# A change to a kernel

A Trainium2 kernel in Tile. Each change is traced through the code before it is run; then its result is given, and at the end why.

## The inputs

From the reference program:

~~~python
D_MODEL = 1024
BATCH = 1
SEQ = 256
DEPTH = 2
DEC_BATCH = 8
DEC_SEQ = 8
PAST_LEN = 2048
PAGE_SIZE = 128
MIX_W = D_MODEL
SSM_W = MIX_W // 2
SSM_P = 16
SSM_G = SSM_W // SSM_P
SSM_N = 64
ATTN_W = MIX_W - SSM_W
HEAD_DIM = 64
N_HEADS = ATTN_W // HEAD_DIM
N_KV = 2
GRP = N_HEADS // N_KV
KV_W = N_KV * HEAD_DIM
IN_W = SSM_W + ATTN_W + 2 * KV_W
WINDOW = 128
D_FF = 2816
PLE_DIM = 256
EPS = 1e-6
NEG_INF = -1e30
DT_MIN = 1e-3
DT_MAX = 1e-1
kernel_name = 'hymba_s5_swa_sink_macaron_step'
F32 = jnp.float32
_drawn_inputs = setup_inputs
def setup_inputs(seed: int = 0) -> dict:
    key = jax.random.key(seed)
    ks = iter(jax.random.split(key, 48))
    def nrm(shape, scale=1.0):
        return jax.random.normal(next(ks), shape, F32) * scale
    def gain(shape):
        return 1.0 + nrm(shape, 0.05)
    L = DEPTH
    inp = {}
    inp['x_prompt'] = nrm((BATCH, SEQ, D_MODEL))
    inp['x_sample'] = nrm((DEC_BATCH, DEC_SEQ, D_MODEL))
    inp['cache_k'] = nrm((L, DEC_BATCH, WINDOW, N_KV, HEAD_DIM))
    inp['cache_v'] = nrm((L, DEC_BATCH, WINDOW, N_KV, HEAD_DIM))
    inp['state_ssm_re'] = nrm((L, DEC_BATCH, SSM_G, SSM_N), 0.5)
    inp['state_ssm_im'] = nrm((L, DEC_BATCH, SSM_G, SSM_N), 0.5)
    inp['p_prompt'] = nrm((L, BATCH, SEQ, PLE_DIM))
    inp['p_sample'] = nrm((L, DEC_BATCH, DEC_SEQ, PLE_DIM))
    inp['ffn1_norm'] = gain((L, D_MODEL))
    inp['ffn1_w_gate'] = nrm((L, D_MODEL, D_FF), D_MODEL ** -0.5)
    inp['ffn1_w_up'] = nrm((L, D_MODEL, D_FF), D_MODEL ** -0.5)
    inp['ffn1_w_down'] = nrm((L, D_FF, D_MODEL), D_FF ** -0.5)
    inp['mix_norm'] = gain((L, D_MODEL))
    inp['w_in'] = nrm((L, D_MODEL, IN_W), D_MODEL ** -0.5)
    inp['ssm_lam_re'] = -0.5 + nrm((L, SSM_G, SSM_N), 0.01)
    inp['ssm_lam_im'] = jnp.pi * jnp.arange(SSM_N, dtype=F32) + nrm((L, SSM_G, SSM_N), 0.01)
    inp['ssm_log_dt'] = jax.random.uniform(next(ks), (L, SSM_G), F32, math.log(DT_MIN), math.log(DT_MAX))
    inp['ssm_b_re'] = nrm((L, SSM_G, SSM_N, SSM_P), (2 * SSM_P) ** -0.5)
    inp['ssm_b_im'] = nrm((L, SSM_G, SSM_N, SSM_P), (2 * SSM_P) ** -0.5)
    inp['ssm_c_re'] = nrm((L, SSM_G, SSM_P, SSM_N), (2 * SSM_N) ** -0.5)
    inp['ssm_c_im'] = nrm((L, SSM_G, SSM_P, SSM_N), (2 * SSM_N) ** -0.5)
    inp['ssm_d'] = nrm((L, SSM_W))
    inp['ssm_w_glu'] = nrm((L, SSM_W, SSM_W), SSM_W ** -0.5)
    inp['ssm_out_norm'] = gain((L, SSM_W))
    inp['attn_sinks'] = nrm((L, N_HEADS), 0.5)
    inp['attn_out_norm'] = gain((L, ATTN_W))
    inp['w_out'] = nrm((L, MIX_W, D_MODEL), MIX_W ** -0.5)
    inp['ffn2_norm'] = gain((L, D_MODEL))
    inp['ffn2_w_gate'] = nrm((L, D_MODEL, D_FF), D_MODEL ** -0.5)
    inp['ffn2_w_up'] = nrm((L, D_MODEL, D_FF), D_MODEL ** -0.5)
    inp['ffn2_w_down'] = nrm((L, D_FF, D_MODEL), D_FF ** -0.5)
    inp['ple_norm'] = gain((L, D_MODEL))
    inp['ple_w_gate'] = nrm((L, D_MODEL, D_MODEL), D_MODEL ** -0.5)
    inp['ple_w_proj'] = nrm((L, PLE_DIM, D_MODEL), PLE_DIM ** -0.5)
    inp['final_norm'] = gain((D_MODEL,))
    return inp
def setup_inputs(seed=0):
    import zlib
    import numpy as np
    out = dict(_drawn_inputs(seed))
    spreads = {}
    factors = {'ssm_lam_re': 17.569, 'attn_sinks': 3.283, 'ffn2_norm': 3.256, 'ple_norm': 32.742}
    for name, (base, spread) in spreads.items():
        noise = np.random.default_rng([zlib.crc32(name.encode()), seed]).standard_normal(out[name].shape)
        drawn = base * np.exp(spread * noise) if base else spread * noise
        out[name] = __import__('jax').numpy.asarray(drawn.astype(out[name].dtype))
    for name, factor in factors.items():
        out[name] = (out[name] * factor).astype(out[name].dtype)
    return out
~~~

## The kernel

This version passes the check below. Parts that the changes do not touch are left out, as marked.

~~~python
import math
from contextlib import ExitStack, nullcontext
import numpy as np
import concourse.bass as bass
import concourse.mybir as mybir
from concourse._compat import with_exitstack
from concourse.masks import make_identity
F32 = mybir.dt.float32
F32R = mybir.dt.float32r
AF = mybir.ActivationFunctionType
OP = mybir.AluOpType
AX = mybir.AxisListType
PSUM = bass.MemoryType.PSUM
DRAM = bass.MemoryType.DRAM
L = 2
P = 128
T = 320
TP = 256
D = 1024
KD = 8
FF = 22
HALVES = ((0, 12), (12, 22))
EPS = 1e-6
NC = 40
G = 32
NPRM = 44
SN = 107
STAT = (0, 107, 213)
PF = 2
WB = 4
MIXSEQ = 'w0 q0 p2 p3 u p8 e p9 v p4 i0 s0 p5 i1 r0 t0 s1 f0 x p6 i2 r1 w1 m0 f1 s2 p7 i3 r2 t1 m1 y0 f2 s3 z0 r3 y0 t2 m2 f3 z1 y0 w2 y1 m3 s4 z2 y1 f4 s5 y1 t3 w3 z3 m4 f5 y2 y2 z4 y2 y3 m5 y3 y3 a z5 z6 g0 g1 A0 n z7 A1 A2 S0 S1 S2 A3 S3'
ABUFS = {"s": 2, "p": 2, "qs": 1, "kc": 1, "vc": 1, "sx": 2, "pj": 1}
PBUFS = {"pa": 2, "pt": 3, "pc": 2, "po": 1}
KCUT = 7
NB = 32
NWARM = 14
LATER = 18
FAFTER = (5, 3, 4)
MAFTER = 2
PAFTER = 1
WTAG = ('pt', 'pt', 'pc', 'pc', 'po', 'pt', 'pc', 'pc')
@with_exitstack
def hybrid_step_kernel(ctx: ExitStack, tc, I, O):
    nc = tc.nc
    V, S, PE, PO = nc.vector, nc.scalar, nc.tensor, nc.gpsimd
    cpool = ctx.enter_context(tc.tile_pool(name="const", bufs=1))
    xpool = ctx.enter_context(tc.tile_pool(name="xres", bufs=1))
    wpool = ctx.enter_context(tc.tile_pool(name="wts", bufs=3))
    big = ctx.enter_context(tc.tile_pool(name="big", bufs=10))
    tab = ctx.enter_context(tc.tile_pool(name="tab", bufs=5))
    aux = ctx.enter_context(tc.tile_pool(name="aux", bufs=1))
    sm = ctx.enter_context(tc.tile_pool(name="small", bufs=1))
    pp_ = ctx.enter_context(tc.tile_pool(name="psum", bufs=1, space=PSUM))
    dram = ctx.enter_context(tc.tile_pool(name="scr", bufs=1, space=DRAM))
    uid = [0]
    def nm(s):
        uid[0] += 1
        return f"{s}_{uid[0]}"
    def bigt(shape, dt=F32):
        return big.tile(shape, dt, name=nm("big"), tag="big")
    def auxt(tag, shape):
        return aux.tile(shape, F32, name=nm(tag), tag=tag, bufs=ABUFS[tag])
    def pst(tag):
        return pp_.tile([P, 512], F32, name=nm(tag), tag=tag, bufs=PBUFS[tag])
    def pct():
        return pst("pc")[:, :T]
    def cp(out, in_):
        S.activation(out, in_, AF.Copy)
    xa = xpool.tile([P, 8, T], F32, name="xa")
    x = [xa[:, m, :] for m in range(8)]
    prm = cpool.tile([P, L * NPRM + 8], F32, name="prm")
    first = [wpool.tile([P, 1024], F32, name=nm("wr"), tag="wr", bufs=4) for _ in range(2)]
# ... lines 73 to 77 left out
        for raw, src in zip(first, firstw):
            headdma.append(nc.sync.dma_start(raw[:, 256 * q : 256 * q + 256],
                                             src[:, 256 * q : 256 * q + 256]).ins)
    zf = sm.tile([P, T], F32, name="zf", tag="ft", bufs=3)
    V.memset(zf, 0.0)
    zr_ = sm.tile([P, T], F32R, name="zr", tag="ft", bufs=3)
# ... lines 84 to 87 left out
    ident = cpool.tile([P, P], F32, name="ident")
    make_identity(nc, ident)
    ones = cpool.tile([P, 1], F32, name="ones")
    PO.memset(ones, 1.0)
    mhalf = cpool.tile([SN, 3], F32, name="mhalf")
    PO.memset(mhalf, -0.5)
    econ = cpool.tile([P, G], F32, name="econ")
    PO.memset(econ, math.e)
    maskp = cpool.tile([P, 384], F32, name="maskp")
    masks = cpool.tile([P, 384], F32, name="masks")
    sinkp = cpool.tile([P, L, 8], F32, name="sinkp")
    sinks = cpool.tile([P, L], F32, name="sinks")
    warm = cpool.tile([P, 1], F32, name="warm")
    S.activation(warm, ones, AF.Copy)
    GF1, GMIX, GF2, GPLE, GSSM, GATT, GDD = 0, 8, 16, 24, 32, 36, 40
    def gcol(l, off, m):
        c = l * NPRM + off + m
        return prm[:, c : c + 1]
# ... lines 106 to 135 left out
    lastdma = []
    def step(side):
        if side is not None:
            with tc.issue_after(lastwl[-1]), tc.issue_after(lastpool[-1]), tc.issue_after(lastdma[-1]):
                next(side, None)
    def wsplit(h, lo, raw, c):
        S.activation(h[:, c], raw[:, c], AF.Copy)
        lastwl.append(V.tensor_tensor(lo[:, c], raw[:, c], h[:, c].bitcast(F32),
                                      op=OP.subtract).ins)
    def wfetch():
        nxt = next(wsrc, None)
        if nxt is None:
            return
        src, n = nxt
        raw = wpool.tile([P, 1024], F32, name=nm("wr"), tag="wr", bufs=4)
        lastdma.append(nc.sync.dma_start(raw[:, :n], src).ins)
        h = wpool.tile([P, 1024], F32R, name=nm("wh"), tag="wh", bufs=WB)
        lo = wpool.tile([P, 1024], F32R, name=nm("wl"), tag="wl", bufs=WB)
        wsplit(h, lo, raw, slice(0, n))
        wready.append((h, lo))
    def wtake():
        while len(wready) < PF + 1:
            k = len(wready)
            wfetch()
            if len(wready) == k:
                break
        return wready.pop(0)
    waiting, held = [], []
    def mm3(ps, h, lo, off, pairs, start, stop):
        n = len(pairs)
        for k, (xh, xl) in enumerate(pairs):
            c = slice((off + k) * P, (off + k + 1) * P)
            with tc.issue_after(held[0]) if held else nullcontext():
                PE.matmul(ps, h[:, c], xh, start=start and k == 0, stop=False)
                PE.matmul(ps, h[:, c], xl, start=False, stop=False)
                mm = PE.matmul(ps, lo[:, c], xh, start=False, stop=stop and k == n - 1)
            if held:
                held[1] -= 3
# ... lines 174 to 180 left out
    class Norm:
        def __init__(self, nb, gain, split=True, pre=1.0):
            self.nb, self.gain, self.split, self.pre = nb, gain, split, pre
            self.acc = None
            self.sums = []
            self.h, self.l = [], []
        def add(self, m, src):
            if self.split:
                self.cut(m, src)
            self.stat(src, last=not self.split and m == self.nb - 1)
        def stat(self, src, mul=None, add=None, last=False):
            first = self.acc is None
            if first:
                self.acc = sm.tile([P, T], F32, name=nm("acc"), tag="acc", bufs=2)
            sq = self.acc if first else sm.tile([P, T], F32, name=nm("sq"), tag="sq", bufs=2)
            if mul is None:
                S.activation(sq, src, AF.Square, scale=self.pre)
            else:
                mul.tensor_tensor(sq, src, src, op=OP.mult)
            if last:
                self.sums.append(sq)
            elif not first:
                (add or V).tensor_tensor(self.acc, self.acc, sq, op=OP.add)
        def cut(self, m, src, scaled=None):
            if m % 4 == 0:
                self.h.append(bigt([P, 4, T], F32R))
                self.l.append(bigt([P, 4, T], F32R))
            h, lo = self.h[m // 4][:, m % 4, :], self.l[m // 4][:, m % 4, :]
            g = self.gain(m)
            if scaled is None:
                S.activation(h, src, AF.Copy, scale=g)
                V.scalar_tensor_tensor(lo, src, g, h.bitcast(F32), op0=OP.mult, op1=OP.subtract)
            else:
                V.scalar_tensor_tensor(src, src, g, scaled, op0=OP.mult, op1=OP.mult)
                S.activation(h, src, AF.Copy)
                V.tensor_tensor(lo, src, h.bitcast(F32), op=OP.subtract)
        def pairs(self):
            return [
                (self.h[m // 4][:, m % 4, :], self.l[m // 4][:, m % 4, :])
                for m in range(self.nb)
            ]
        def finish(self, then=None, hold=0):
            ps = pst("pa")
            for c, t0 in enumerate(STAT):
                sums = [self.acc] + self.sums
                for i, a in enumerate(sums):
                    mm = PE.matmul(ps[:SN, c : c + 1], a[:, t0 : t0 + SN], ones, start=i == 0,
                              stop=i == len(sums) - 1)
            ms = sm.tile([SN, 3], F32, name=nm("ms"), tag="ms", bufs=2)
            V.tensor_scalar(ms, ps[:SN, :3], 1.0 / (self.nb * P), EPS, op0=OP.mult, op1=OP.add)
            r4 = sm.tile([SN, 3], F32, name=nm("r4"), tag="r4", bufs=2)
            lastpool.append(PO.tensor_tensor(r4, ms, mhalf, op=OP.pow).ins)
            if then is None:
                return self.spread(r4)
            def later():
                pr = self.spread(r4)
                r = sm.tile([P, T], F32, name=nm("r"), tag="r", bufs=2)
                if self.pre == 1.0:
                    V.tensor_copy(r, pr)
                else:
                    V.tensor_scalar(r, pr, self.pre, None, op0=OP.mult)
                then(r)
            waiting.append([hold or LATER, later])
            if hold:
                held[:] = [mm.ins, hold]
        def spread(self, r4):
            pr = pst("pa")
            for c, t0 in enumerate(STAT):
                PE.transpose(pr[:, t0 : t0 + SN], r4[:, c : c + 1].to_broadcast([SN, P]),
                             ident[:SN, :SN])
            return pr[:, :T]
    def ffn(l, idx, pre, post, side=None, after=3, head=False):
# ... lines 253 to 255 left out
        def got(v):
            nonlocal r
            r = v
        if after < 5:
            S.activation(warm, pre.acc[:, 0:1], AF.Silu)
        for hi_, (m0, m1) in enumerate(HALVES):
            at = []
            def act(m, pg, pu):
                t = sm.tile([P, T], F32, name=nm("ft"), tag="ft", bufs=3)
                V.tensor_tensor(t, pg, r, op=OP.mult)
                S.activation(t, t, AF.Silu)
                a = sm.tile([P, T], F32, name=nm("fa"), tag="fa", bufs=2)
                V.tensor_tensor(a, pu, t, op=OP.mult)
                if (m - m0) % 2 == 0:
                    at.append(bigt([P, 2, 2, T], F32R))
                h, lo = at[-1][:, m % 2, 0, :], at[-1][:, m % 2, 1, :]
                S.activation(h, a, AF.Copy)
                V.tensor_tensor(lo, a, h.bitcast(F32), op=OP.subtract)
                step(side)
# ... lines 275 to 307 left out
            for mo in range(8):
# ... lines 309 to 313 left out
                t = sm.tile([P, T], F32, name=nm("fd"), tag="ft", bufs=3)
# ... lines 315 to 319 left out
    wb_d = [dram.tile([4, P, 1024], F32, name=f"wbd{l}") for l in range(L)]
    wc_d = [dram.tile([4, P, 1024], F32, name=f"wcd{l}") for l in range(L)]
    kt_d = [dram.tile([512, 240], F32, name=f"ktd{l}") for l in range(L)]
    tt_d = [dram.tile([P, 4096], F32, name=f"ttd{l}") for l in range(L)]
    gtab = []
    TWO_PI = 2.0 * math.pi
# ... lines 326 to 328 left out
    MAGIC = 12582912.0
    def st(name, shape=(P, G), bufs=1):
        return sm.tile(list(shape), F32, name=nm(name), tag=name, bufs=bufs)
    def cmul(orr, oi, ar, ai, br, bi, shape):
        t1 = st("cm1", (P, 4, G))
        t2 = st("cm2", (P, 4, G))
        n = shape[1]
        V.tensor_tensor(t1[:, :n], ar, br, op=OP.mult)
        V.tensor_tensor(t2[:, :n], ai, bi, op=OP.mult)
        V.tensor_tensor(orr, t1[:, :n], t2[:, :n], op=OP.subtract)
        t3 = st("cm3", (P, 4, G))
        t4 = st("cm4", (P, 4, G))
        V.tensor_tensor(t3[:, :n], ar, bi, op=OP.mult)
        V.tensor_tensor(t4[:, :n], ai, br, op=OP.mult)
        V.tensor_tensor(oi, t3[:, :n], t4[:, :n], op=OP.add)
    def powers(pr, pi):
        PO.memset(pr[:, 0, :], 1.0)
        PO.memset(pi[:, 0, :], 0.0)
        for m in (1, 2, 4):
            shp = [P, m, G]
            cmul(pr[:, m + 1 : 2 * m + 1, :], pi[:, m + 1 : 2 * m + 1, :],
                 pr[:, m : m + 1, :].to_broadcast(shp), pi[:, m : m + 1, :].to_broadcast(shp),
                 pr[:, 1 : m + 1, :], pi[:, 1 : m + 1, :], shp)
    def prep(l):
        yield
        lam = st("lam", (P, 3, G))
        nc.sync.dma_start(lam, I["lam"][l])
        lr, li, ld = lam[:, 0], lam[:, 1], lam[:, 2]
        bt = auxt("kc", [P, 2, G, 16])
        nc.sync.dma_start(bt, I["bt"][l])
        ct = auxt("vc", [P, 2, G, 16])
        nc.sync.dma_start(ct, I["ct"][l])
        pr, pi = st("pwr", (P, 9, G)), st("pwi", (P, 9, G))
        dt = st("dt")
        PO.tensor_tensor(dt, econ, ld, op=OP.pow)
        zr, zi = st("zr"), st("zi")
        PO.tensor_tensor(zr, lr, dt, op=OP.mult)
        PO.tensor_tensor(zi, li, dt, op=OP.mult)
        er = st("er")
        PO.tensor_tensor(er, econ, zr, op=OP.pow)
        yield
        if l == 0:
            zt = auxt("sx", [P, 4, 112])
# ... lines 372 to 385 left out
        V.tensor_scalar(zi, zi, 0.5, None, op0=OP.mult)
        h2 = st("h2")
        V.tensor_tensor(h2, zi, zi, op=OP.mult)
# ... lines 389 to 393 left out
        V.scalar_tensor_tensor(sn, sn, 1.0, zi, op0=OP.add, op1=OP.mult)
# ... lines 395 to 397 left out
        V.tensor_scalar(cs, cs, 1.0, None, op0=OP.add)
        t = st("pt")
        V.tensor_tensor(t, sn, sn, op=OP.mult)
# ... lines 401 to 404 left out
        V.scalar_tensor_tensor(us, sn, 2.0, cs, op0=OP.mult, op1=OP.mult)
# ... lines 406 to 425 left out
        V.tensor_tensor(t, uc, uc, op=OP.mult)
        V.tensor_tensor(er, us, us, op=OP.mult)
        V.tensor_tensor(t, t, er, op=OP.add)
# ... lines 429 to 450 left out
        am = st("am")
        V.tensor_scalar(am, pr[:, 1, :], -1.0, None, op0=OP.add)
        den, d2 = st("den"), st("d2")
        V.tensor_tensor(den, lr, lr, op=OP.mult)
        V.tensor_tensor(d2, li, li, op=OP.mult)
        V.tensor_tensor(den, den, d2, op=OP.add)
        V.reciprocal(den, den)
        qr, qi, q2 = st("qr"), st("qi"), st("q2")
        V.tensor_tensor(qr, am, lr, op=OP.mult)
        V.tensor_tensor(q2, pi[:, 1, :], li, op=OP.mult)
        V.tensor_tensor(qr, qr, q2, op=OP.add)
        V.tensor_tensor(qr, qr, den, op=OP.mult)
        V.tensor_tensor(qi, pi[:, 1, :], lr, op=OP.mult)
        V.tensor_tensor(q2, am, li, op=OP.mult)
        V.tensor_tensor(qi, qi, q2, op=OP.subtract)
        V.tensor_tensor(qi, qi, den, op=OP.mult)
        shb = [P, G, 16]
        bb = auxt("sx", [P, 2, G, 16])
        tb = auxt("s", [P, G, 16])
        qrb, qib = qr.unsqueeze(2).to_broadcast(shb), qi.unsqueeze(2).to_broadcast(shb)
        V.tensor_tensor(bb[:, 0], bt[:, 0], qrb, op=OP.mult)
        V.tensor_tensor(tb, bt[:, 1], qib, op=OP.mult)
        V.tensor_tensor(bb[:, 0], bb[:, 0], tb, op=OP.subtract)
        V.tensor_tensor(bb[:, 1], bt[:, 1], qrb, op=OP.mult)
        V.tensor_tensor(tb, bt[:, 0], qib, op=OP.mult)
        V.tensor_tensor(bb[:, 1], bb[:, 1], tb, op=OP.add)
        qb = auxt("sx", [P, 1088])
        bst = qb[:, 0:512].rearrange("p (g c) -> p g c", c=16)
        V.tensor_copy(bst[0:64], bb[0:64, 0])
        V.tensor_copy(bst[64:128], bb[64:128, 1])
        yield
        q = qb[:, 512:1088].rearrange("p (t k g) -> p t k g", t=2, k=9)
        prr, pir = st("prr", (P, 8, G)), st("pir", (P, 8, G))
        for k in range(8):
            cp(prr[:, 7 - k], pr[:, k])
            cp(pir[:, 7 - k], pi[:, k])
        V.tensor_copy(q[0:64, 0, 0:8], prr[0:64])
        V.tensor_copy(q[64:128, 0, 0:8], pir[64:128])
        V.tensor_scalar(q[0:64, 1, 0:8], pir[0:64], -1.0, None, op0=OP.mult)
        V.tensor_copy(q[64:128, 1, 0:8], prr[64:128])
        yield
        for gb in range(4):
            es = []
            for hf in range(2):
                gs = slice(gb * 8 + hf * 4, gb * 8 + hf * 4 + 4)
                e = auxt("s", [P, 4, 8, 16])
                e2 = auxt("p", [P, 4, 8, 16])
                sh = [P, 4, 8, 16]
                for i, o in ((0, e), (1, e2)):
                    V.tensor_tensor(
                        o,
                        q[:, i, 0:8, gs].rearrange("p k g -> p g k").unsqueeze(3).to_broadcast(sh),
                        bb[:, i, gs, :].unsqueeze(2).to_broadcast(sh), op=OP.mult)
                V.tensor_tensor(e, e, e2, op=OP.add)
                es.append(e)
            yield
            for hf in range(2):
                wst = auxt("p", [P, 4, P])
                pw = pst("pa")
                for g in range(4):
                    PE.transpose(pw[:, g * P : (g + 1) * P],
                                 es[hf][:, g].rearrange("p k q -> p (k q)"), ident)
                cp(wst, pw.rearrange("p (g c) -> p g c", g=4))
                nc.sync.dma_start(wb_d[l][gb][:, hf * 512 : hf * 512 + 512],
                                  wst.rearrange("p g c -> p (g c)"))
            yield
        qc = q
        V.tensor_copy(qc[0:64, 0], pr[0:64])
        V.tensor_scalar(qc[64:128, 0], pi[64:128], -1.0, None, op0=OP.mult)
        V.tensor_scalar(qc[0:64, 1], pi[0:64], -1.0, None, op0=OP.mult)
        V.tensor_scalar(qc[64:128, 1], pr[64:128], -1.0, None, op0=OP.mult)
        ktd = kt_d[l][:, 112:].rearrange("(p b q j) c -> j b p q c", b=2, q=4, j=4)
        pk = None
        for gb in range(4):
            cas = []
            for hf in range(2):
                gs = slice(gb * 8 + hf * 4, gb * 8 + hf * 4 + 4)
                ca = auxt("s", [P, 4, 9, 16])
                c2 = auxt("p", [P, 4, 9, 16])
                sh = [P, 4, 9, 16]
                for i, o in ((0, ca), (1, c2)):
                    V.tensor_tensor(
# ... lines 533 to 551 left out
            if gb % 2 == 1:
                if gb == 1:
                    kt2 = auxt("kc", [P, 2, 512])
                kt = kt2[:, gb // 2]
                cp(kt, pk)
                for j in range(4):
                    p0 = j * 32 + (j % 2) * 16
                    nc.sync.dma_start(ktd[j, gb // 2],
                                      kt[p0 : p0 + 16].rearrange("p (q c) -> p q c", c=P))
            yield
        src = kt_d[l].rearrange("(p g) c -> p g c", g=G)
        for i in range(8):
            dst = tt_d[l][i * 16 : i * 16 + 16, :].rearrange("p (g c) -> p g c", c=P)
            PO.dma_start(dst, src[:, :, (7 - i) * 16 : (7 - i) * 16 + P])
            if i % 4 == 3:
                yield
    def mix(l, pre, post):
        xs = pre.pairs()
        rr = []
        pend = []
        groups = [0]
        tabs = {}
        ud = dram.tile([4 * P, 8, NC], F32, name=f"ud{l}")
        def load(kind, gb):
            t = tabs[kind, gb] = tab.tile([P, 8, P], F32, name=nm(kind), tag="tab")
            src = {"wb": wb_d[l][gb], "wc": wc_d[l][gb], "tt": tt_d[l][:, gb * 1024 : (gb + 1) * 1024]}
            nc.sync.dma_start(t.rearrange("p g c -> p (g c)"), src[kind])
        for gb in range(4):
            load("wb", gb)
        u2 = bigt([P, 4, 8, NC])
        U = bigt([P, G, NC])
        Vt = bigt([P, G, NC])
        qT = bigt([P, 4, T])
        kv = []
        def proj(m):
            h, lo = wtake()
            ps = pct() if m in (0, 1, 4, 5, 6, 7) else pst("pt")[:, :T]
            mm3(ps, h, lo, 0, xs, True, True)
            pend.append((m, ps))
            groups[0] += 1
            if groups[0] == MAFTER:
                pre.finish(rr.append)
            drain()
        def proj2(m):
            w = [wtake(), wtake()]
            ps = [pct(), pct()]
            for k0, k1 in ((0, KCUT), (KCUT, 8)):
                for p, (wh, wl) in zip(ps, w):
                    mm3(p, wh, wl, k0, xs[k0:k1], k0 == 0, k1 == 8)
            pend.extend(((m, ps[0]), (m + 1, ps[1])))
            groups[0] += 2
            if groups[0] == MAFTER:
                pre.finish(rr.append)
            drain()
        def drain(need=None):
            if need is not None and not rr and any(m == need for m, _ in pend):
                waiting.pop(0)[1]()
            while rr and pend:
                evac(*pend.pop(0))
        def evac(m, ps):
            r = rr[0]
            if m < 4:
                V.tensor_tensor(u2[:, m].rearrange("p j c -> p c j"),
                                ps.rearrange("p (c j) -> p c j", j=8),
                                r.rearrange("p (c j) -> p c j", j=8), op=OP.mult)
            elif m < 8:
                V.tensor_tensor(qT[:, m - 4, :], ps, r, op=OP.mult)
            else:
                t = sm.tile([P, T], F32, name=nm("kv"), tag=f"kv{m}", bufs=1)
                V.tensor_tensor(t, ps, r, op=OP.mult)
                PO.dma_start(O["kvT"][l, m - 8], t)
                kv.append(t)
        behind = []
        def shuffle(k):
            for gb in range(4):
                drain(gb)
                nc.sync.dma_start(ud[gb * P : gb * P + P], u2[:, gb])
            src = ud.rearrange("(g p) j c -> j p g c", p=16)
            for j in range(8):
                nc.sync.dma_start(U[j * 16 : j * 16 + 16], src[j])
        def chunk_in(gb):
            pv = pst("pa")
            for g in range(8):
                for e in range(0, P, 64):
                    mm = PE.matmul(pv[e : e + 64, g * NC : (g + 1) * NC],
                                   tabs["wb", gb][:, g, e : e + 64], U[:, gb * 8 + g, :],
                                   start=True, stop=True)
            behind[:] = [mm.ins]
            cp(Vt[:, gb * 8 : gb * 8 + 8, :], pv[:, : 8 * NC].rearrange("p (g c) -> p g c", g=8))
        gr, gi, ect, est, dec = gtab[l]
        H = bigt([P, G, NC])
        fin = st("fin", (P, G, 9))
        h0 = st("h0", (P, G, 8))
        nc.sync.dma_start(h0, I["h0"][l])
        PO.memset(H[:, :, 0:1], 0.0)
        S.activation(H[:, :, NB:NC], h0, AF.Copy)
        def rotate(gb):
            gs = slice(gb * 8, gb * 8 + 8)
            v = Vt[:, gs, 0:NB]
            c, z = ect[:, gs], est[:, gs]
            tg = auxt("s", [P, 3, 8, NB])
            t, w, g = tg[:, 0], tg[:, 1], tg[:, 2]
            def turn(src):
                V.tensor_tensor(t, src, c, op=OP.mult)
                V.tensor_tensor(w[0:64], src[64:128], z[64:128], op=OP.mult)
                V.tensor_tensor(w[64:128], src[0:64], z[0:64], op=OP.mult)
            turn(v)
            V.tensor_tensor(t, t, w, op=OP.subtract)
            V.tensor_tensor_scan(g.rearrange("p g c -> p (g c)"),
                                 dec[:, gs].rearrange("p g c -> p (g c)"),
                                 t.rearrange("p g c -> p (g c)"), 0.0, OP.mult, OP.add)
            turn(g)
            V.tensor_tensor(H[:, gs, 1:NB], t[:, :, 0 : NB - 1], w[:, :, 0 : NB - 1], op=OP.add)
            V.tensor_tensor(fin[:, gs, 8:9], t[:, :, NB - 1 : NB], w[:, :, NB - 1 : NB], op=OP.add)
        kct = auxt("kc", [P, 8, P])
        nc.sync.dma_start(kct, I["kc"][l])
        vct = auxt("vc", [P, 8, P])
        nc.sync.dma_start(vct, I["vc"][l])
        ya = bigt([P, 4, T])
        vtok = sm.tile([P, 3, P], F32, name=nm("vtok"), tag="vtok", bufs=1)
        qs = auxt("qs", [P, 8, 2, 32])
        hold = {}
        def attn_setup():
            kT, vT = kv
            hold["kT"] = kT
            pv = pst("pt")
            for c, t0 in enumerate((0, P, T - P)):
                PE.transpose(pv[:, c * P : (c + 1) * P], vT[:, t0 : t0 + P], ident)
            cp(vtok, pv[:, : 3 * P].rearrange("p (c d) -> p c d", c=3))
            PO.memset(qs, 0.0)
        def sample_q():
            for kvh in range(2):
                pz = slice(kvh * 64, kvh * 64 + 64)
                cp(qs[pz, :, kvh, :].rearrange("p b (m i) -> p m b i", m=4),
                   qT[pz, :, TP:T].rearrange("p m (b i) -> p m b i", i=8))
        class Prompt:
            def __init__(self, m):
                self.m = m
            def scores(self):
                m, kT = self.m, hold["kT"]
                s = self.s = auxt("s", [P, 2, 386])
                PO.tensor_copy(s[:, :, 0:386:385],
                               sinkp[:, l, 2 * m : 2 * m + 2].unsqueeze(2).to_broadcast([P, 2, 2]))
                for k in range(2):
                    pz = slice(k * 64, k * 64 + 64)
                    ps = pst("pt")
                    PE.matmul(ps[:, 0:256], qT[pz, m, P : 2 * P], kT[pz, 0:256],
                              start=True, stop=True)
                    PE.matmul(ps[:, 256:384], qT[pz, m, 0:P], kT[pz, 0:P], start=True, stop=True)
                    V.scalar_tensor_tensor(s[:, k, 1:385], ps[:, 0:384], 0.125, maskp,
                                           op0=OP.mult, op1=OP.add)
                mneg = sm.tile([P, 2, 2], F32, name=nm("mneg"), tag="mneg", bufs=2)
                dn = sm.tile([P, 2, 2, 2], F32, name=nm("dn"), tag="dn", bufs=2)
# ... lines 705 to 713 left out
            def flip(self):
                pt = self.pt = auxt("p", [P, 6, P])
                for n in (1, 0):
                    pp = pst("pt")
                    for kb in range(n + 1):
                        for k in range(2):
                            c = kb * 2 + k
                            r0 = (1 if n else 257) + kb * P
                            PE.transpose(pp[:, c * P : (c + 1) * P], self.s[:, k, r0 : r0 + P], ident)
                    w = 2 * (n + 1)
                    cp(pt[:, 2 * n : 2 * n + w], pp[:, : w * P].rearrange("p (c q) -> p c q", c=w))
            def mix(self):
                po = pst("po")
                for n in (1, 0):
                    for kb in range(n + 1):
                        for k in range(2):
                            PE.matmul(po[k * 64 : k * 64 + 64, n * P : (n + 1) * P],
                                      vtok[:, kb, k * 64 : k * 64 + 64],
                                      self.pt[:, 2 * n + kb * 2 + k, :], start=kb == 0, stop=kb == n)
                cp(ya[:, self.m, 0:TP], po[:, 0:TP])
        class Sample:
            def __init__(self, tp):
                self.tp = tp
            def scores(self):
                tp = self.tp
                if tp == 0:
                    sample_q()
                ps = pst("pt")[:, :384].rearrange("p (t c) -> p t c", t=2)
                for t in range(2):
                    for bl in range(2):
                        b = 4 * tp + 2 * t + bl
                        PE.matmul(ps[bl * 64 : bl * 64 + 64, t, 0:P],
                                  qs[:, b].rearrange("p k c -> p (k c)"), kct[:, b, :],
                                  start=True, stop=True)
                for t in range(2):
                    b = 4 * tp + 2 * t
                    PE.matmul(ps[:, t, P:192], qs[:, b : b + 2].rearrange("p b k c -> p (b k c)"),
                              hold["kT"][:, TP:T], start=True, stop=True)
                s = self.s = sm.tile([P, 2, 193], F32, name=nm("ss"), tag="ss", bufs=2)
# ... lines 753 to 761 left out
                mneg = sm.tile([P, 2], F32, name=nm("sneg"), tag="sneg", bufs=2)
                V.tensor_reduce(mneg, s, axis=AX.X, op=OP.max, negate=True)
                dn = sm.tile([P, 2, 2], F32, name=nm("sdn"), tag="sdn", bufs=2)
# ... lines 765 to 770 left out
            def flip(self):
                pp = pst("pt")
                for t in range(2):
                    PE.transpose(pp[:, t * P : (t + 1) * P], self.s[:, t, 0:P], ident)
                for t in range(2):
                    PE.transpose(pp[:, (2 + t) * P : (3 + t) * P], self.s[:, t, 64:192], ident)
                pt = self.pt = auxt("p", [P, 4, P])
                cp(pt, pp.rearrange("p (t c) -> p t c", t=4))
            def mix(self):
                tp = self.tp
                if tp == 0:
                    hold["pos"] = pst("po")
                pos = hold["pos"][:, :256].rearrange("p (b c) -> p b c", b=8)
                pt = self.pt.rearrange("p (h b) (l k c) -> p h k (b l) c", h=2, l=2, k=2)
                for k in range(2):
                    PE.matmul(pos[k * 64 : k * 64 + 64, 4 * tp : 4 * tp + 4, :],
                              vtok[64:, 2, k * 64 : k * 64 + 64], pt[64:, 1, k],
                              start=True, stop=False)
                for b in range(4):
                    for k in range(2):
                        PE.matmul(pos[k * 64 : k * 64 + 64, 4 * tp + b, :],
                                  vct[:, 4 * tp + b, k * 64 : k * 64 + 64], pt[:, 0, k, b],
                                  start=False, stop=b == 3)
                if tp == 1:
                    cp(ya[:, :, TP:T].rearrange("p m (b i) -> p b m i", i=8),
                       pos.rearrange("p b (m i) -> p b m i", m=4))
        yg = bigt([P, 4, T])
        ygh, ygl = bigt([P, 4, T], F32R), bigt([P, 4, T], F32R)
        def chunk_out(gb):
            tt_, wc_ = tabs["tt", gb], tabs["wc", gb]
            yx = auxt("sx", [NC, 8, 8, 16])
            py = pst("pa")
            for g2 in range(4):
                for src, w, first in ((U, tt_, True), (H, wc_, False)):
                    for e in range(2):
                        g8 = g2 * 2 + e
                        PE.matmul(py[e * 64 : e * 64 + NC, g2 * P : (g2 + 1) * P],
                                  src[:, gb * 8 + g8, :], w[:, g8, :],
                                  start=first, stop=not first)
                if g2 == 1:
                    yield
            for e in range(2):
                cp(yx[:, :, e::2, :].rearrange("c j g p -> c g j p"),
                   py[e * 64 : e * 64 + NC].rearrange("c (g j p) -> c g j p", g=4, j=8))
            yield
            po = pst("pa")
            for j in range(8):
                PE.transpose(po[:, j * NC : (j + 1) * NC],
                             yx[:, j].rearrange("c g p -> c (g p)"), ident[:NC, :NC])
            V.scalar_tensor_tensor(yg[:, gb, :].rearrange("p (c j) -> p j c", j=8),
                                   u2[:, gb], gcol(l, GDD, gb),
                                   po[:, :T].rearrange("p (j c) -> p j c", j=8),
                                   op0=OP.mult, op1=OP.add)
            t = sm.tile([P, T], F32, name=nm("ge"), tag="ft", bufs=3)
            S.activation(t, yg[:, gb, :], AF.Square, scale=math.sqrt(0.044715))
            V.scalar_tensor_tensor(t, t, 1.0, yg[:, gb, :], op0=OP.add, op1=OP.mult)
            S.activation(t, t, AF.Tanh, scale=math.sqrt(2.0 / math.pi))
            V.scalar_tensor_tensor(yg[:, gb, :], t, 1.0, yg[:, gb, :], op0=OP.add, op1=OP.mult)
            S.activation(ygh[:, gb, :], yg[:, gb, :], AF.Copy)
            V.tensor_tensor(ygl[:, gb, :], yg[:, gb, :], ygh[:, gb, :].bitcast(F32),
                            op=OP.subtract)
            yield
        ns = Norm(4, lambda m: gcol(l, GSSM, m), pre=0.25)
        na = Norm(4, lambda m: gcol(l, GATT, m))
        ygp = [(ygh[:, k, :], ygl[:, k, :]) for k in range(4)]
        def glu(mp):
            h, lo = wtake()
            for mm in range(2):
                m = mp * 2 + mm
                ps = pct()
                mm3(ps, h, lo, mm * 4, ygp, True, True)
                t = sm.tile([P, T], F32, name=nm("gs"), tag="ft", bufs=3)
                S.activation(t, ps, AF.Tanh, scale=0.25)
                V.scalar_tensor_tensor(yg[:, m, :], t, 1.0, yg[:, m, :], op0=OP.add, op1=OP.mult)
                ns.stat(yg[:, m, :])
        acc = {}
        def wout(n, mp):
            h, lo = wtake()
            for mm in range(2):
                mo = mp * 2 + mm
                nrm = ns if n == "wos" else na
                first = mo not in acc
                if first:
                    acc[mo] = pst(WTAG[mo])[:, :T]
                mm3(acc[mo], h, lo, mm * 4, nrm.pairs(), first, not first)
                if not first:
                    V.tensor_tensor(x[mo], x[mo], acc[mo], op=OP.add)
                    post(mo)
        def attn_norm():
            for m in range(4):
                na.stat(ya[:, m, :])
            na.finish(lambda ra: [na.cut(m, ya[:, m, :], ra) for m in range(4)], 12)
        def ssm_norm():
            ns.finish(lambda rs: [ns.cut(m, yg[:, m, :], rs) for m in range(4)], 12)
        un = [Prompt(m) for m in range(4)] + [Sample(0), Sample(1)]
        co = [chunk_out(gb) for gb in range(4)]
        ops = {
            "p": proj, "q": proj2, "i": chunk_in, "u": shuffle, "r": rotate,
            "v": lambda k: attn_setup(), "s": lambda k: un[k].scores(),
            "f": lambda k: un[k].flip(), "m": lambda k: un[k].mix(),
            "y": lambda k: next(co[k], None), "g": glu,
            "a": lambda k: attn_norm(), "n": lambda k: ssm_norm(),
            "x": lambda k: ple_load(l), "z": ple_proj,
            "t": lambda k: load("tt", k), "w": lambda k: load("wc", k),
            "e": lambda k: S.activation(warm, rr[0][:, 0:1], AF.Exp),
            "A": lambda k: wout("woa", k), "S": lambda k: wout("wos", k),
        }
        for o in seq:
            with tc.issue_after(behind[0]) if behind and o[0] in "pzg" else nullcontext():
                ops[o[0]](int(o[1:] or 0))
        shp = [P, G, 8]
        ft = auxt("s", [P, 2, G, 8])
        V.tensor_tensor(ft[:, 0], h0, gr.unsqueeze(2).to_broadcast(shp), op=OP.mult)
        for a, b in ((0, 64), (64, 0)):
            V.tensor_tensor(ft[a : a + 64, 1], h0[b : b + 64],
                            gi[b : b + 64].unsqueeze(2).to_broadcast([64, G, 8]), op=OP.mult)
        V.tensor_tensor(ft[:, 0], ft[:, 0], Vt[:, :, NB:NC], op=OP.add)
        V.tensor_tensor(fin[:, :, 0:8], ft[:, 0], ft[:, 1], op=OP.add)
        PO.dma_start(O["hf"][l], fin)
        PO.dma_start(O["kcs"][l], kct[:, :, 8:P])
        PO.dma_start(O["vcs"][l], vct[8:P])
    pj_now = {}
    def ple_load(l):
        pj = pj_now["pj"] = auxt("pj", [P, 8, T])
        praw = pj[:, 6:8]
        nc.sync.dma_start(praw, I["pT"][l])
        pp = bigt([P, 2, 2, T], F32R)
        for k in range(2):
            S.activation(pp[:, k, 0, :], praw[:, k, :], AF.Copy)
            V.tensor_tensor(pp[:, k, 1, :], praw[:, k, :], pp[:, k, 0, :].bitcast(F32),
                            op=OP.subtract)
        pj_now["pairs"] = [(pp[:, k, 0, :], pp[:, k, 1, :]) for k in range(2)]
    def ple_proj(m):
        if m % 4 == 0:
            pj_now["w"] = wtake()
        ps = pct()
        mm3(ps, *pj_now["w"], (m % 4) * 2, pj_now["pairs"], True, True)
        cp(pj_now["pj"][:, m, :], ps)
    def ple(l, pre, post):
        xs = pre.pairs()
        r = None
        def got(v):
            nonlocal r
            r = v
# ... lines 915 to 917 left out
        def gate(m, pg):
            t = sm.tile([P, T], F32, name=nm("pg"), tag="ft", bufs=3)
            V.tensor_tensor(t, pg, r, op=OP.mult)
            S.activation(t, t, AF.Sigmoid)
            V.tensor_tensor(t, pj[:, m, :], t, op=OP.mult)
            V.tensor_tensor(x[m], x[m], t, op=OP.add)
            post(m)
# ... lines 925 to 934 left out
    for raw in first:
        next(wsrc)
        wready.append((wpool.tile([P, 1024], F32R, name=nm("wh"), tag="wh", bufs=WB),
                       wpool.tile([P, 1024], F32R, name=nm("wl"), tag="wl", bufs=WB)))
# ... lines 939 to 967 left out
        S.activation(x[m], x[m], AF.Copy, scale=gf)
    r = pre.finish()
    for i, (m0, m1) in enumerate(((0, 1), (1, 3), (3, 6), (6, 8))):
# ... lines 971 to 973 left out
def _blocks(w, mper, kper=None):
    n, k, m = w.shape
    a = w.reshape(n, k // P, P, m // (P * mper), mper, P)
    a = a.transpose(0, 3, 2, 4, 1, 5)
    return a.reshape(n, m // (P * mper), P, mper * (k // P) * P)
def _cols(v):
    n, f = v.shape
    return v.reshape(n, f // P, P).transpose(2, 0, 1)
def _layout(inp):
    np_ = {k: np.asarray(v) for k, v in inp.items()}
    A = {}
# ... lines 985 to 1038 left out
_OUTS = {
# ... lines 1040 to 1045 left out
def _build(arrays):
    import concourse.bacc as _bacc
    import concourse.tile as _tile
    nc = _bacc.Bacc("TRN2", target_bir_lowering=False, num_devices=1,
                     dynamic_dma_scratch_size=4096)
    I = {
        n: nc.dram_tensor(n, a.shape, mybir.dt.from_np(a.dtype), kind="ExternalInput").ap()
        for n, a in arrays.items()
    }
    O = {n: nc.dram_tensor("o_" + n, s, F32, kind="ExternalOutput").ap() for n, s in _OUTS.items()}
    with _tile.TileContext(nc) as tc:
        hybrid_step_kernel(tc, I, O)
    return nc
# ... lines 1059 to 1069 left out
    hf = R["hf"].reshape(L, 2, 64, G, 9)
# ... lines 1071 to 1074 left out
def kernel(**inputs):
    from concourse.bass_utils import run_bass_kernel_spmd as _run
    arrays = _layout(inputs)
    nc = _build(arrays)
    r = _run(nc, [arrays], core_ids=[0])
    return _unlayout({n: np.asarray(r.results[0]["o_" + n]) for n in _OUTS})
~~~

## The check

Each version is built for the chip and then run in the instruction-level simulator with its race detector on. The run must end, and the outputs must be finite and agree with the reference within bounds. A version can fail by a data race, a semaphore race, a deadlock, NaN or inf, wrong values, a read of memory that it has not written, or a refusal by the build. The simulator fills memory that was never written with NaN and refuses most reads of bytes that still belong to an earlier tile. Tile gives a tile its slot at its first write; tiles of one tag take their slots in the order in which the code first writes them, while other ready work may be reordered; a deadlock over slots is found when the kernel is built.

## Change 1, to the kernel above

~~~diff
--- before.py
+++ after.py
@@ -28,7 +28,7 @@
 STAT = (0, 107, 213)
 PF = 2
 WB = 4
-MIXSEQ = 'w0 q0 p2 p3 u p8 e p9 v p4 i0 s0 p5 i1 r0 t0 s1 f0 x p6 i2 r1 w1 m0 f1 s2 p7 i3 r2 t1 m1 y0 f2 s3 z0 r3 y0 t2 m2 f3 z1 y0 w2 y1 m3 s4 z2 y1 f4 s5 y1 t3 w3 z3 m4 f5 y2 y2 z4 y2 y3 m5 y3 y3 a z5 z6 g0 g1 A0 n z7 A1 A2 S0 S1 S2 A3 S3'
+MIXSEQ = 'w0 q0 p2 p3 u p8 e p9 v p4 t0 s0 w1 p5 s1 x f0 p6 i0 r0 i1 r1 f1 i2 r2 i3 r3 m0 t1 y0 s2 y0 p7 m1 s3 f2 w2 y1 t2 m2 f3 y1 m3 s4 z0 t3 w3 y2 z1 f4 y2 z2 s5 z3 y3 f5 y2 y1 y0 m4 z4 y3 y3 z5 z6 m5 a g0 g1 A0 n z7 A1 A2 S0 S1 S2 A3 S3'
 ABUFS = {"s": 2, "p": 2, "qs": 1, "kc": 1, "vc": 1, "sx": 2, "pj": 1}
 PBUFS = {"pa": 2, "pt": 3, "pc": 2, "po": 1}
 KCUT = 7
@@ -153,6 +153,9 @@
         lo = wpool.tile([P, 1024], F32R, name=nm("wl"), tag="wl", bufs=WB)
         wsplit(h, lo, raw, slice(0, n))
         wready.append((h, lo))
+    def later_load(out, src):
+        with tc.issue_after(lastdma[-1]):
+            nc.sync.dma_start(out, src)
     def wtake():
         while len(wready) < PF + 1:
             k = len(wready)
@@ -351,6 +354,8 @@
                  pr[:, 1 : m + 1, :], pi[:, 1 : m + 1, :], shp)
     def prep(l):
         yield
+        if l == 0:
+            yield
         lam = st("lam", (P, 3, G))
         nc.sync.dma_start(lam, I["lam"][l])
         lr, li, ld = lam[:, 0], lam[:, 1], lam[:, 2]
@@ -465,6 +470,7 @@
         V.tensor_tensor(qi, qi, q2, op=OP.subtract)
         V.tensor_tensor(qi, qi, den, op=OP.mult)
         shb = [P, G, 16]
+        yield
         bb = auxt("sx", [P, 2, G, 16])
         tb = auxt("s", [P, G, 16])
         qrb, qib = qr.unsqueeze(2).to_broadcast(shb), qi.unsqueeze(2).to_broadcast(shb)
@@ -480,40 +486,6 @@
         V.tensor_copy(bst[64:128], bb[64:128, 1])
         yield
         q = qb[:, 512:1088].rearrange("p (t k g) -> p t k g", t=2, k=9)
-        prr, pir = st("prr", (P, 8, G)), st("pir", (P, 8, G))
-        for k in range(8):
-            cp(prr[:, 7 - k], pr[:, k])
-            cp(pir[:, 7 - k], pi[:, k])
-        V.tensor_copy(q[0:64, 0, 0:8], prr[0:64])
-        V.tensor_copy(q[64:128, 0, 0:8], pir[64:128])
-        V.tensor_scalar(q[0:64, 1, 0:8], pir[0:64], -1.0, None, op0=OP.mult)
-        V.tensor_copy(q[64:128, 1, 0:8], prr[64:128])
-        yield
-        for gb in range(4):
-            es = []
-            for hf in range(2):
-                gs = slice(gb * 8 + hf * 4, gb * 8 + hf * 4 + 4)
-                e = auxt("s", [P, 4, 8, 16])
-                e2 = auxt("p", [P, 4, 8, 16])
-                sh = [P, 4, 8, 16]
-                for i, o in ((0, e), (1, e2)):
-                    V.tensor_tensor(
-                        o,
-                        q[:, i, 0:8, gs].rearrange("p k g -> p g k").unsqueeze(3).to_broadcast(sh),
-                        bb[:, i, gs, :].unsqueeze(2).to_broadcast(sh), op=OP.mult)
-                V.tensor_tensor(e, e, e2, op=OP.add)
-                es.append(e)
-            yield
-            for hf in range(2):
-                wst = auxt("p", [P, 4, P])
-                pw = pst("pa")
-                for g in range(4):
-                    PE.transpose(pw[:, g * P : (g + 1) * P],
-                                 es[hf][:, g].rearrange("p k q -> p (k q)"), ident)
-                cp(wst, pw.rearrange("p (g c) -> p g c", g=4))
-                nc.sync.dma_start(wb_d[l][gb][:, hf * 512 : hf * 512 + 512],
-                                  wst.rearrange("p g c -> p (g c)"))
-            yield
         qc = q
         V.tensor_copy(qc[0:64, 0], pr[0:64])
         V.tensor_scalar(qc[64:128, 0], pi[64:128], -1.0, None, op0=OP.mult)
@@ -565,6 +537,40 @@
             PO.dma_start(dst, src[:, :, (7 - i) * 16 : (7 - i) * 16 + P])
             if i % 4 == 3:
                 yield
+        prr, pir = st("prr", (P, 8, G)), st("pir", (P, 8, G))
+        for k in range(8):
+            cp(prr[:, 7 - k], pr[:, k])
+            cp(pir[:, 7 - k], pi[:, k])
+        V.tensor_copy(q[0:64, 0, 0:8], prr[0:64])
+        V.tensor_copy(q[64:128, 0, 0:8], pir[64:128])
+        V.tensor_scalar(q[0:64, 1, 0:8], pir[0:64], -1.0, None, op0=OP.mult)
+        V.tensor_copy(q[64:128, 1, 0:8], prr[64:128])
+        yield
+        for gb in range(4):
+            es = []
+            for hf in range(2):
+                gs = slice(gb * 8 + hf * 4, gb * 8 + hf * 4 + 4)
+                e = auxt("s", [P, 4, 8, 16])
+                e2 = auxt("p", [P, 4, 8, 16])
+                sh = [P, 4, 8, 16]
+                for i, o in ((0, e), (1, e2)):
+                    V.tensor_tensor(
+                        o,
+                        q[:, i, 0:8, gs].rearrange("p k g -> p g k").unsqueeze(3).to_broadcast(sh),
+                        bb[:, i, gs, :].unsqueeze(2).to_broadcast(sh), op=OP.mult)
+                V.tensor_tensor(e, e, e2, op=OP.add)
+                es.append(e)
+            yield
+            for hf in range(2):
+                wst = auxt("p", [P, 4, P])
+                pw = pst("pa")
+                for g in range(4):
+                    PE.transpose(pw[:, g * P : (g + 1) * P],
+                                 es[hf][:, g].rearrange("p k q -> p (k q)"), ident)
+                cp(wst, pw.rearrange("p (g c) -> p g c", g=4))
+                nc.sync.dma_start(wb_d[l][gb][:, hf * 512 : hf * 512 + 512],
+                                  wst.rearrange("p g c -> p (g c)"))
+            yield
     def mix(l, pre, post):
         xs = pre.pairs()
         rr = []
@@ -625,10 +631,10 @@
         def shuffle(k):
             for gb in range(4):
                 drain(gb)
-                nc.sync.dma_start(ud[gb * P : gb * P + P], u2[:, gb])
+                PO.dma_start(ud[gb * P : gb * P + P], u2[:, gb])
             src = ud.rearrange("(g p) j c -> j p g c", p=16)
             for j in range(8):
-                nc.sync.dma_start(U[j * 16 : j * 16 + 16], src[j])
+                PO.dma_start(U[j * 16 : j * 16 + 16], src[j])
         def chunk_in(gb):
             pv = pst("pa")
             for g in range(8):
@@ -642,7 +648,7 @@
         H = bigt([P, G, NC])
         fin = st("fin", (P, G, 9))
         h0 = st("h0", (P, G, 8))
-        nc.sync.dma_start(h0, I["h0"][l])
+        later_load(h0, I["h0"][l])
         PO.memset(H[:, :, 0:1], 0.0)
         S.activation(H[:, :, NB:NC], h0, AF.Copy)
         def rotate(gb):
@@ -670,6 +676,7 @@
         ya = bigt([P, 4, T])
         vtok = sm.tile([P, 3, P], F32, name=nm("vtok"), tag="vtok", bufs=1)
         qs = auxt("qs", [P, 8, 2, 32])
+        na = Norm(4, lambda m: gcol(l, GATT, m))
         hold = {}
         def attn_setup():
             kT, vT = kv
@@ -684,6 +691,22 @@
                 pz = slice(kvh * 64, kvh * 64 + 64)
                 cp(qs[pz, :, kvh, :].rearrange("p b (m i) -> p m b i", m=4),
                    qT[pz, :, TP:T].rearrange("p m (b i) -> p m b i", i=8))
+        def attn_stat(m):
+            if na.acc is None:
+                na.acc = sm.tile([P, T], F32, name=nm("acc"), tag="acc", bufs=2)
+                hold["acc"] = True
+            else:
+                hold["acc"] = False
+            if m is not None:
+                sq = na.acc if hold["acc"] else sm.tile([P, T], F32, name=nm("sq"), tag="sq", bufs=2)
+                S.activation(sq[:, 0:TP], ya[:, m, 0:TP], AF.Square)
+                if not hold["acc"]:
+                    V.tensor_tensor(na.acc[:, 0:TP], na.acc[:, 0:TP], sq[:, 0:TP], op=OP.add)
+                return
+            sq = sm.tile([P, 4, 64], F32, name=nm("sq"), tag="sq", bufs=2)
+            S.activation(sq, ya[:, :, TP:T], AF.Square)
+            V.tensor_tensor(sq[:, 0:2], sq[:, 0:2], sq[:, 2:4], op=OP.add)
+            V.tensor_tensor(na.acc[:, TP:T], sq[:, 0], sq[:, 1], op=OP.add)
         class Prompt:
             def __init__(self, m):
                 self.m = m
@@ -731,6 +754,7 @@
                                       vtok[:, kb, k * 64 : k * 64 + 64],
                                       self.pt[:, 2 * n + kb * 2 + k, :], start=kb == 0, stop=kb == n)
                 cp(ya[:, self.m, 0:TP], po[:, 0:TP])
+                attn_stat(self.m)
         class Sample:
             def __init__(self, tp):
                 self.tp = tp
@@ -794,6 +818,7 @@
                 if tp == 1:
                     cp(ya[:, :, TP:T].rearrange("p m (b i) -> p b m i", i=8),
                        pos.rearrange("p b (m i) -> p b m i", m=4))
+                    attn_stat(None)
         yg = bigt([P, 4, T])
         ygh, ygl = bigt([P, 4, T], F32R), bigt([P, 4, T], F32R)
         def chunk_out(gb):
@@ -831,7 +856,6 @@
                             op=OP.subtract)
             yield
         ns = Norm(4, lambda m: gcol(l, GSSM, m), pre=0.25)
-        na = Norm(4, lambda m: gcol(l, GATT, m))
         ygp = [(ygh[:, k, :], ygl[:, k, :]) for k in range(4)]
         def glu(mp):
             h, lo = wtake()
@@ -857,11 +881,9 @@
                     V.tensor_tensor(x[mo], x[mo], acc[mo], op=OP.add)
                     post(mo)
         def attn_norm():
-            for m in range(4):
-                na.stat(ya[:, m, :])
-            na.finish(lambda ra: [na.cut(m, ya[:, m, :], ra) for m in range(4)], 12)
+            na.finish(lambda ra: [na.cut(m, ya[:, m, :], ra) for m in range(4)])
         def ssm_norm():
-            ns.finish(lambda rs: [ns.cut(m, yg[:, m, :], rs) for m in range(4)], 12)
+            ns.finish(lambda rs: [ns.cut(m, yg[:, m, :], rs) for m in range(4)])
         un = [Prompt(m) for m in range(4)] + [Sample(0), Sample(1)]
         co = [chunk_out(gb) for gb in range(4)]
         ops = {
@@ -893,7 +915,7 @@
     def ple_load(l):
         pj = pj_now["pj"] = auxt("pj", [P, 8, T])
         praw = pj[:, 6:8]
-        nc.sync.dma_start(praw, I["pT"][l])
+        later_load(praw, I["pT"][l])
         pp = bigt([P, 2, 2, T], F32R)
         for k in range(2):
             S.activation(pp[:, k, 0, :], praw[:, k, :], AF.Copy)
~~~

### Trace

1. Hunks in order.
 - `MIXSEQ`: the table loads, `i`, `r`, `y`, `m`, `z` letters are reordered. Among others this touches tags `tab` (5), `s` (2), `p` (2), `sx` (2) and PSUM tags `pa` (2), `pt` (3), `pc` (2), `po` (1).
 - `later_load`: a sync DMA with an order edge behind `lastdma[-1]`.
 - `prep`: one extra `yield` for layer 0 and one before `bb`; the block writing `wb_d` moves behind the `wc`/`kt`/`tt` block. Buffers `q`, `prr`, `pir`, `e`, `e2`, `wst`.
 - `shuffle`: `ud` and `U` DMAs go from sync to `PO`.
 - `h0` and `praw` loads use `later_load`.
 - `na` is built earlier; `attn_stat` accumulates squares per head pair, tags `acc` and `sq` (2 each).
 - `attn_norm` and `ssm_norm`: the loop over `na.stat` goes, and `finish` loses its hold of 12.

2. `later_load`: does `lastdma[-1]` exist when it is called? `wfetch` appends to it, and mixing follows an ffn that takes weights. The edge only orders two issues on the sync queue; data readiness remains with Tile's semaphores. No cycle is visible: the weight fetch behind which the load stands does not depend on the `h0` or `praw` that it loads.

3. `prep`: does `q` hold the right numbers after the move? Rows `q[..., 0:8]` are rewritten in all four quadrant/index pieces by `V.tensor_copy(q[0:64, 0, 0:8], prr[0:64])` and its three neighbours, before the `e` products read `q[:, i, 0:8, gs]`. The `qc` values, nine columns, are written before their own reads. Column 8 is not read by the moved block. `bb` keeps its own `sx` slot. `bt` shares tag `kc` with `kt2`, but its last printed reads are in `bb`'s formation, ahead of `kt2`. Lines 533 to 551 are unseen.

4. Extra yields: can the generator be left unfinished before `load("wb", gb)`? The code that drains the side generator lies in left-out lines of `ffn` and of the tail, so this cannot be decided from the printed text; no verdict rests on it.

5. `shuffle` on `PO`: `ud` is written by four DMAs and read by eight. The skill page on DMA says two DMAs through one engine or queue are not ordered, and a reader must wait for the completion semaphore. `ud` is a Tile DRAM tile, so the write-to-read dependency gets its wait. Both sides are FP32, so no cast is involved, and DMA from that queue may reach SBUF and DRAM.

6. Tables, tag `tab`, five slots. First writes: `wb0..wb3`, `w0`, `t0`, `w1`, `t1`, `w2`, `t2`, `t3`, `w3`. `t0` is the sixth tile and needs `wb0`, freed by `i0`. `w1` needs `i1`, `t1` needs `i2`, `w2` needs `i3`. Does `i0` depend on anything behind `t0`? It reads `wb0` and `U`; neither uses `tab` again. `t2` and `t3` use the slots of `w0` and `t0`, freed when the second `y0` ends its matmuls; `w3` uses one freed by the second `y1`. The weight DMAs are other tiles and can be scheduled ahead of a waiting table load. This chain is satisfiable.

7. Tag `s`: `s0`, `s1`, `r0`, `r1`, `r2`, `r3`, `s2`, `s3`. `f0` frees the first slot for `r0`; the rotations' buffers die within `rotate`; `f1` frees the other and does not depend on any rotation. Tag `p`: `f0 f1`, `m0 m1`, `f2`, `m2`, `f3`, `m3`, `f4 f5`, `m4 m5`: at most two live. Tag `po`: `m4` opens `pos`, `m5` closes it, and no `po` tile is first written between. All satisfied.

8. `chunk_out`, call by call. Call 1 first-writes `py` (`pa`) and does `g2` 0 and 1. Call 2 does `g2` 2 and 3, first-writes `yx` (`sx`) and copies `py` out. Call 3 first-writes `po` (`pa`) by transposes of `yx`, and so is the last reader of `yx`. In the old sequence `y0 y0 y0 y1 y1 y1 y2 y2 y2 y3 y3 y3` each generator finishes before the next starts. In the new one the subsequence is `y0 y0 y1 y1 y2 y2 y3 y2 y1 y0 y3 y3`.

9. Slots of `sx` (`ABUFS["sx"]` is 2). The second `y0` writes `yx0` in slot one; the second `y1` writes `yx1` in slot two. Neither has had call 3. The second `y2` must first-write `yx2`: a third live tile. It must wait for `yx0` or `yx1` to be released, i.e. for the third `y0` or third `y1`, both later in the sequence.

10. Could those later calls simply be scheduled earlier? Ready work may be reordered, so the question is whether `po` of `y1` or `y0` can be first-written without `yx2`. The `pa` first writes from here in code order are `py0`, `py1`, `py2`, `py3`, `po2`, `po1`, `po0`, then `po3`. No norm's `pa` tile helps: `a` and `n` come after all of these. First writes within a tag keep code order, so `po1` and `po0` cannot precede `po2`. The first write of `po2` is `PE.transpose(po[:, j * NC : (j + 1) * NC], yx[:, j]...)`, which reads `yx2`.

11. The cycle: `yx2` needs a slot from `yx0` or `yx1`; their release needs the transposes into `po0` or `po1`; those first writes stand behind `po2`; `po2` reads `yx2`. The two `pa` slots tighten it: `py0` and `py1` are copied out by their second calls, then `py2` holds one slot until copied into `yx2`, and `py3` takes the other until `yx3`, still later in `sx`. So even the slot for `po2` is missing. Every member lies in one `mix` call, so the first layer already meets it. No freedom in ordering other work breaks it.

12. Does an earlier `sx` tile or a different shape alter this? `prep`'s tiles share the tag, but they can only occupy more of it. `bufs=ABUFS[tag]` fixes two slots, and `yx` is `[NC, 8, 8, 16]` each time.

13. `attn_stat`: does `na.acc` have all columns before `finish`? `m0` writes `[:, 0:TP]` by `S.activation`, `m1..m3` add, and `attn_stat(None)` at `m5` writes `[:, TP:T]` from all four blocks: `sq[:, 0:2]` plus `sq[:, 2:4]`, then `sq[:, 0]` plus `sq[:, 1]`. `a` follows `m5`, so the statistic is complete and fully written. The early `acc` tile sits beside `ns.acc`; `pre.acc` is finished by then. Operands are SBUF, legal for both engines.

14. `finish` without hold: `waiting` gets `LATER` and `held` is not reset to this norm. This alters placement only as far as the printed lines show; `mm3`'s treatment of `waiting` is partly unseen.

15. Weighing: steps 2 to 7, 13 and 14 yield no fault from printed lines, and step 4 is undecidable. The interleaved `y` calls of steps 8 to 11 form a closed slot cycle on every schedule. It is expected to be found when the kernel is built, before any value is computed, so a deadlock is the forecast.

Verdict before the run: it deadlocks (chance of passing: 4 in 100).

### Result

The version deadlocked.

~~~text
DeadlockException: Deadlock detected!
Tile sx_649_3778 (needed by I-3811, InstActivation from kernel.py::68) is waiting for a slot of tag 'sx' of pool 'aux' (bufs=2); all of that tag's slots are held by sx_607_3567, sx_629_3685.
Tile wr_728_4245 (needed by I-4246, InstDMACopy from kernel.py::151) is waiting for a slot of tag 'wr' of pool 'wts' (bufs=4); all of that tag's slots are held by wr_696_4069, wr_705_4113, wr_714_4161, wr_723_4213.
Tile wh_697_4071 (needed by I-4073, InstActivation from kernel.py::142) is waiting for a slot of tag 'wh' of pool 'wts' (bufs=4); all of that tag's slots are held by wh_615_3610, wh_644_3762, wh_672_3928, wh_684_4008.
If the tiles on a line above must be live at the same time, raise bufs= for their tag or give some of them another tag.
  line 1100, in kernel: nc = _build(arrays)
  line 1078, in _build: with _tile.TileContext(nc) as tc:
~~~

## Trying a fix

Steps 9 to 11 found it: sx_649 is the yx of the second y2, while sx_607 and sx_629 are yx0 and yx1, still awaiting third calls. The wr and wh lines likely follow. Moving the third y0 ahead of the second y2 supplies the slot.

~~~diff
--- before.py
+++ after.py
@@ -29,5 +29,5 @@
 PF = 2
 WB = 4
-MIXSEQ = 'w0 q0 p2 p3 u p8 e p9 v p4 t0 s0 w1 p5 s1 x f0 p6 i0 r0 i1 r1 f1 i2 r2 i3 r3 m0 t1 y0 s2 y0 p7 m1 s3 f2 w2 y1 t2 m2 f3 y1 m3 s4 z0 t3 w3 y2 z1 f4 y2 z2 s5 z3 y3 f5 y2 y1 y0 m4 z4 y3 y3 z5 z6 m5 a g0 g1 A0 n z7 A1 A2 S0 S1 S2 A3 S3'
+MIXSEQ = 'w0 q0 p2 p3 u p8 e p9 v p4 t0 s0 w1 p5 s1 x f0 p6 i0 r0 i1 r1 f1 i2 r2 i3 r3 m0 t1 y0 s2 y0 p7 m1 s3 f2 w2 y1 t2 m2 f3 y1 m3 s4 z0 t3 w3 y2 z1 f4 y0 y2 z2 s5 z3 y3 f5 y2 y1 m4 z4 y3 y3 z5 z6 m5 a g0 g1 A0 n z7 A1 A2 S0 S1 S2 A3 S3'
 ABUFS = {"s": 2, "p": 2, "qs": 1, "kc": 1, "vc": 1, "sx": 2, "pj": 1}
 PBUFS = {"pa": 2, "pt": 3, "pc": 2, "po": 1}
~~~

The y order becomes 0 0 1 1 2 0 2 3 2 1 3 3, so at most two yx tiles are live. While py2 holds one pa slot, po0 takes the other; later py3 leaves one for po2 and then po1. No tile grows and no table load moves. The remaining risk is a second fault in the reordered prep or norm placement that the slot cycle hid; passing is likely. Chance of passing: 84 in 100.

The patched version passed the check.

The pass confirms that moving one third `y0` call clears the deadlock, and that no second fault behind it fails this check; the patched version was not run on a chip. The patch cures the fault. It gives up only the late place of that `y0`, and keeps the other interleaving and every other hunk. None of those hunks was tested alone.

## Why change 1 failed

The rule is stated with the check: first writes of one tag keep code order, and once all slots of the tag are held, a further tile must wait until an earlier one releases its slot. Before the change, each `y` generator made its third call before the next generator's first, so one `yx` at a time was live and the two `sx` slots never ran out.

On a chip. The build stops while the instructions are being ordered, so no program exists and nothing reaches a chip.

The trace in hindsight. Steps 8 to 11 decided it, and the message confirms the waiting `sx` tile and its two holders. Step 4 rested on left-out lines about draining the `prep` generator, and steps 3 and 14 touched unseen lines. The patched version changes only `MIXSEQ`, so the moved `prep` block, the extra yields, the `shuffle` DMAs on `PO`, `later_load` and `attn_stat` pass the check together in the simulator. The trace named no second fault, and the run showed none.

To carry over. When a change interleaves generator steps that keep a pooled tile across calls, count the tiles first-written but not yet last-read at each step against the tag's `bufs`, and check whether the releasing calls also first-write a shared tag behind the blocked one.
